# A change to a kernel

A Trainium2 kernel in Tile. Each change is traced through the code before it is run; then its result is given, and at the end why.

## The inputs

From the reference program:

~~~python
D_MODEL = 1024
BATCH = 1
SEQ = 512
DEPTH = 1
CHUNK = 64
Q_BLOCK = 128
N_MEM = 256
HEAD_DIM = 64
A_HEADS = 4
A_QK_DIM = HEAD_DIM
A_V_DIM = 2 * HEAD_DIM
B_HEADS = 8
B_DIM = HEAD_DIM
B_LEFT_CHUNKS = 8
B_BAND = B_LEFT_CHUNKS + 1
REL_CLIP = 128
C_HEADS = 4
C_DIM = 128
D_FF = 2816
ROPE_THETA = 10000.0
EPS = 1e-6
NEG = -1e30
N_BRANCH = 3
A_Q = A_HEADS * 2 * A_QK_DIM
A_V = A_HEADS * A_V_DIM
B_W = B_HEADS * B_DIM
C_W = C_HEADS * C_DIM
BRANCH_W = 512
IN_COLS = 2 * A_Q + A_V + 3 * B_W + C_W
kernel_name = "hybrid_streaming_diff_chunk_mem_layer"
_first_inputs = setup_inputs
_narrow_inputs = setup_inputs
~~~

The reference program's inputs, by name, type and shape:

~~~text
x: float32 [1, 512, 1024]
mem: float32 [1, 256, 1024]
ffn1_norm: float32 [1, 1024]
ffn1_wg: float32 [1, 1024, 2816]
ffn1_wu: float32 [1, 1024, 2816]
ffn1_wd: float32 [1, 2816, 1024]
mix_norm: float32 [1, 1024]
w_in: float32 [1, 1024, 3584]
a_q_norm: float32 [1, 64]
a_k_norm: float32 [1, 64]
a_lambda: float32 [1, 4, 64]
a_sub_norm: float32 [1, 128]
b_q_norm: float32 [1, 64]
b_k_norm: float32 [1, 64]
b_rel_bias: float32 [1, 8, 257]
mem_norm: float32 [1, 1024]
w_mem_kv: float32 [1, 1024, 1024]
c_q_norm: float32 [1, 128]
c_k_norm: float32 [1, 128]
w_gate: float32 [1, 1024, 3072]
b_gate: float32 [1, 3072]
w_branch: float32 [1, 3, 512, 1024]
w_out: float32 [1, 1024, 1024]
ffn2_norm: float32 [1, 1024]
ffn2_wg: float32 [1, 1024, 2816]
ffn2_wu: float32 [1, 1024, 2816]
ffn2_wd: float32 [1, 2816, 1024]
final_norm: float32 [1, 1024]
~~~

## The kernel

This version passes the check below.

~~~python
import math
from contextlib import ExitStack
import numpy as np
import concourse.bass as bass
import concourse.tile as tile
from concourse import mybir
from concourse.masks import make_identity
from concourse._compat import with_exitstack
F32 = mybir.dt.float32
F32R = mybir.dt.float32r
AF = mybir.ActivationFunctionType
ALU = mybir.AluOpType
AX = mybir.AxisListType
PSUM = bass.MemoryType.PSUM
P = 128
D = 1024
S = 512
NT = S // P
ND = D // P
DFF = 2816
NF = DFF // P
NM = 256
NMT = NM // P
EPS = 1e-6
NEG = -1e30
AHEAD = 600
LAMBDA_INIT = 0.8 - 0.6 * math.exp(-0.3 * 0)
C_SCALE = 128 ** -0.5
@with_exitstack
def layer_kernel(ctx: ExitStack, tc: tile.TileContext, a: dict, out: bass.AP):
    nc = tc.nc
    base = ctx.enter_context(tc.tile_pool(name="base", bufs=1))
    pp = ctx.enter_context(tc.tile_pool(name="pp", bufs=1, space=PSUM, reuse_waits="tile"))
    BANKS = {"s": 2, "g": 2, "p": 1, "o": 1, "t": 2}
    def f32(ap):
        return ap.bitcast(F32)
    def bank(tag):
        return pp.tile([P, 512], F32, tag=tag, name="ps_" + tag, bufs=BANKS[tag])
    turn = [0]
    def pair():
        tags = (("s", "s"), ("g", "g"), ("p", "o"))[turn[0] % 3]
        turn[0] += 1
        return [bank(t) for t in tags]
    def buf4k(name):
        return base.tile([P, 1024], F32, tag="raw", name=name, bufs=5)
    def split(raw, hi, lo):
        nc.scalar.copy(out=hi, in_=raw)
        nc.vector.tensor_tensor(out=lo, in0=raw, in1=f32(hi), op=ALU.subtract)
    norm_pool = [None]
    def scratch(name):
        pool, tag, bufs = norm_pool[0]
        return pool.tile([P, 1024], F32, tag=tag, name=name, bufs=bufs)
    def load(src, n):
        raw = buf4k("wraw")[:, :n]
        dst = raw
        if len(src.shape) == 3:
            dst = raw.rearrange("p (a b) -> p a b", a=src.shape[1])
        nc.sync.dma_start(out=dst, in_=src)
        return raw
    def weight(src, n, pool=None, tags=("whi", "wlo"), bufs=4):
        raw = load(src, n)
        hi, lo = ((pool or base).tile([P, 1024], F32R, tag=t, name=t, bufs=bufs)[:, :n] for t in tags)
        split(raw, hi, lo)
        return hi, lo
    def mm3(ps, st, mv, first, last):
        nc.tensor.matmul(ps, lhsT=st[0], rhs=mv[0], start=first, stop=False)
        nc.tensor.matmul(ps, lhsT=st[0], rhs=mv[1], start=False, stop=False)
        return nc.tensor.matmul(ps, lhsT=st[1], rhs=mv[0], start=False, stop=last)
    def tiny(name, n=8, bufs=4):
        return base.tile([P, 8], F32, tag="y_" + name, name=name, bufs=bufs)[:, :n]
    def rsqrt(ms, who=""):
        n = ms.shape[-1]
        rs = tiny("rs" + who, n)
        nc.gpsimd.tensor_tensor(out=rs, in0=ms, in1=mhalf[:, :n], op=ALU.pow)
        return rs
    def rsqrt_mean(ss, n, inv, who):
        ms = tiny("ms" + who, n)
        nc.vector.tensor_scalar(out=ms, in0=ss, scalar1=inv, scalar2=EPS, op0=ALU.mult, op1=ALU.add)
        return rsqrt(ms, who)
    def load_gain(name):
        g = scratch("gain")
        nc.sync.dma_start(out=g, in_=a[name].partition_broadcast(P))
        return g
    def square_half(src, dump, ss):
        nc.scalar.activation(out=dump, in_=src, func=AF.Square, scale=1.0 / 32.0, accum_out=ss)
    def norm_half(xn, src, rs, gain, dh):
        d = slice(dh * 512, dh * 512 + 512)
        nc.vector.scalar_tensor_tensor(out=xn[:, d], in0=src[:, d], scalar=rs, in1=gain[:, d],
                                       op0=ALU.mult, op1=ALU.mult)
    def transpose_half(xn, hh, hl, t, dh):
        ps = bank("t")
        for k in range(4):
            c = (dh * 4 + k) * P
            nc.tensor.transpose(ps[:, k * P:(k + 1) * P], xn[:, c:c + P], ident)
        cols = slice(t * P, (t + 1) * P)
        split(ps.rearrange("p (k t) -> p k t", k=4), hh[:, dh * 4:dh * 4 + 4, cols], hl[:, dh * 4:dh * 4 + 4, cols])
    def norm_T(src, ss, gain, h, t):
        ms = tiny("ms", 1)
        nc.vector.tensor_scalar(out=ms, in0=ss[:, 0:1], scalar1=EPS, scalar2=ss[:, 1:2], op0=ALU.add, op1=ALU.add)
        rs = rsqrt(ms)
        xn = scratch("xn")
        for dh in range(2):
            norm_half(xn, src, rs, gain, dh)
            transpose_half(xn, h[0], h[1], t, dh)
    def rows_T(src, gain, h, t):
        ss = tiny("ss", 2)
        dump = scratch("sq")
        for dh in range(2):
            d = slice(dh * 512, dh * 512 + 512)
            square_half(src[:, d], dump[:, d], ss[:, dh:dh + 1])
        norm_T(src, ss, gain, h, t)
    def new_hT():
        hh = base.tile([P, ND, S], F32R, tag="hh", name="hh")
        hl = base.tile([P, ND, S], F32R, tag="hl", name="hl")
        return hh, hl
    memp = tc.tile_pool(name="memp", bufs=1, reuse_waits="tile")
    mem_pool = memp.__enter__()
    norm_pool[0] = (mem_pool, "norm", 3)
    x_dram = nc.dram_tensor("x_mid", (S, D), F32, kind="Internal").ap()
    x_sb = base.tile([P, NT, D], F32, tag="xy", name="x_sb")
    x_v = a["x"].rearrange("(t p) d -> p t d", p=P)
    for t in range(NT):
        nc.sync.dma_start(out=x_sb[:, t, :], in_=x_v[:, t, :])
        if t == 0:
            gain1 = load_gain("ffn1_norm")
    ident = base.tile([P, P], F32, name="ident")
    make_identity(nc, ident)
    identr = base.tile([P, P], F32R, name="identr")
    nc.vector.tensor_copy(out=identr, in_=ident)
    mhalf = base.tile([P, 8], F32, name="mhalf")
    nc.vector.memset(mhalf, -0.5)
    def add_product(x_sb, stat, nk, w, scale, after=None, rest_tags=None):
        chunks = [(k, min(2, nk - k)) for k in range(0, nk, 2)]
        ntail = 3
        sss = {}
        for dh in range(2):
            d = slice(dh * 512, dh * 512 + 512)
            acc = pair() + pair()
            def chunk(c, *where):
                k0, n = c
                src = w[k0 * P:(k0 + n) * P, d].rearrange("(k p) d -> p k d", p=P)
                return weight(src, n * 512, *where)
            def mms(t, c, wc):
                k0, n = c
                for k in range(n):
                    mm3(acc[t], stat(k0 + k, t), (wc[0][:, k * 512:k * 512 + 512], wc[1][:, k * 512:k * 512 + 512]),
                        k0 + k == 0, k0 + k == nk - 1)
            for c in chunks[:-ntail]:
                wc = chunk(c)
                for t in range(NT):
                    mms(t, c, wc)
            where = [(base, rest_tags, 2)] * 2 + [()] if rest_tags else [()] * ntail
            rest = [(c, chunk(c, *wh)) for c, wh in zip(chunks[-ntail:], where)]
            for t in range(NT):
                for c, wc in rest:
                    mms(t, c, wc)
                nc.vector.scalar_tensor_tensor(out=x_sb[:, t, d], in0=acc[t], scalar=scale, in1=x_sb[:, t, d],
                                               op0=ALU.mult, op1=ALU.add)
                if after:
                    if dh == 0:
                        sss[t] = tiny("sst", 2)
                    square_half(x_sb[:, t, d], acc[t], sss[t][:, dh:dh + 1])
                    if dh == 1:
                        after(t, sss[t])
    def ffn(pre, x_sb, h, after, between=None):
        w1 = a[pre + "_w1"]
        wd = a[pre + "_wd"]
        hh, hl = h
        nf = NF // 2
        with tc.tile_pool(name=pre, bufs=1, reuse_waits="tile") as fp:
            for half in range(2):
                f0 = half * nf
                gt = []
                def up_mm(ps, w, c0, c1):
                    for k in range(ND):
                        o = slice(k * P, (k + 1) * P)
                        mm3(ps[:, c0:c1], (w[0][:, o], w[1][:, o]), (hh[:, k, c0:c1], hl[:, k, c0:c1]),
                            k == 0, k == ND - 1)
                def finish(ps_g, ps_u):
                    sg = fp.tile([P, S], F32, tag="sg", name="sg", bufs=2)
                    nc.scalar.activation(out=sg, in_=ps_g, func=AF.Silu)
                    pr = fp.tile([P, S], F32, tag="pr", name="pr", bufs=2)
                    nc.vector.tensor_tensor(out=pr, in0=sg, in1=ps_u, op=ALU.mult)
                    gh = fp.tile([P, S], F32R, tag="gh", name="gh", bufs=nf)
                    gl = fp.tile([P, S], F32R, tag="gl", name="gl", bufs=nf)
                    split(pr, gh, gl)
                    gt.append((gh, gl))
                ft = 0
                while ft < nf:
                    group = 2 if half == 0 and ft == 0 else 1
                    ws, pss = [], []
                    for i in range(group):
                        ws.append([weight(w1[f0 + ft + i, j], 1024) for j in range(2)])
                        pss.append(pair())
                    for c0, c1 in [(0, 256), (256, 512)] if group == 2 else [(0, 512)]:
                        for i in range(group):
                            for j in range(2):
                                up_mm(pss[i][j], ws[i][j], c0, c1)
                    for i in range(group):
                        finish(*pss[i])
                    ft += group
                def stat(k, t):
                    return tuple(g[:, t * P:(t + 1) * P] for g in gt[k])
                add_product(x_sb, stat, nf, wd[f0 * P:(f0 + nf) * P, :], 0.5, after if half else None)
                if half == 0 and between:
                    between()
    mT = [mem_pool.tile([P, ND, NM], F32R, name=n) for n in ("mh", "ml")]
    def mem_rows():
        gain = load_gain("mem_norm")
        for t in range(NMT):
            mt = scratch("mt")
            nc.sync.dma_start(out=mt, in_=a["mem"][t * P:(t + 1) * P, :])
            rows_T(mt, gain, mT, t)
    h1 = new_hT()
    for t in range(NT):
        rows_T(x_sb[:, t, :], gain1, h1, t)
    mix_in = {}
    def row_mix(t, ss):
        if t == 0:
            mix_in["g"] = load_gain("mix_norm")
            mix_in["h"] = new_hT()
        norm_T(x_sb[:, t, :], ss, mix_in["g"], mix_in["h"], t)
        nc.sync.dma_start(out=x_dram[t * P:(t + 1) * P, :], in_=x_sb[:, t, :])
    ffn("ffn1", x_sb, h1, row_mix, between=mem_rows)
    h2 = mix_in["h"]
    def heads(ap, n):
        return ap.rearrange("p (h d) -> p h d", h=n)
    def rows_product(acc, actT, w, c0, **where):
        for c in range(4):
            wc = weight(w[c * 256:(c + 1) * 256, c0:c0 + 512].rearrange("(k p) n -> p k n", p=P), 1024, **where)
            for t, ps in enumerate(acc):
                for j in range(2):
                    k, o = 2 * c + j, slice(j * 512, j * 512 + 512)
                    mm3(ps, tuple(m[:, k, t * P:(t + 1) * P] for m in actT), (wc[0][:, o], wc[1][:, o]),
                        k == 0, k == ND - 1)
        return acc
    def head_norm(src, dst, sq):
        nh, hd = src.shape[1], src.shape[2]
        nc.scalar.activation(out=sq, in_=src, func=AF.Square)
        ss = tiny("hss", nh)
        nc.vector.tensor_reduce(out=ss, in_=sq, axis=AX.X, op=ALU.add)
        rs = rsqrt_mean(ss, nh, 1.0 / hd, "h")
        nc.vector.tensor_tensor(out=dst, in0=src, in1=rs.unsqueeze(2).broadcast_to([P, nh, hd]), op=ALU.mult)
    def norm4(ps, yn, sq, gain):
        head_norm(heads(ps, 4), heads(yn, 4), heads(sq, 4))
        v = heads(yn, 4)
        nc.vector.tensor_tensor(out=v, in0=v, in1=gain.unsqueeze(1).broadcast_to([P, 4, 128]), op=ALU.mult)
        return yn
    def heads_T(yn, dst, cols):
        ps = bank("t")
        for h in range(4):
            nc.tensor.transpose(ps[:, h * P:(h + 1) * P], yn[:, h * P:(h + 1) * P], ident)
        split(heads(ps, 4), dst[0][:, :, cols], dst[1][:, :, cols])
    mem_w = dict(pool=mem_pool, tags=("mwh", "mwl"), bufs=2)
    gck = mem_pool.tile([P, P], F32, name="gck")
    nc.sync.dma_start(out=gck, in_=a["c_k_norm"].partition_broadcast(P))
    mkT = [base.tile([P, 4, NM], F32R, tag="w4", name=n, bufs=2) for n in ("mkh", "mkl")]
    mk_ps = rows_product([bank("s") for _ in range(NMT)], mT, a["w_mem_kv"], 0, **mem_w)
    for t in range(NMT):
        yn = mem_pool.tile([P, 512], F32, tag="mk", name="mk", bufs=3)
        sq = mem_pool.tile([P, 512], F32, tag="mk", name="mksq", bufs=3)
        heads_T(norm4(mk_ps[t], yn, sq, gck), mkT, slice(t * P, (t + 1) * P))
    mv_ps = rows_product([bank("s") for _ in range(NMT)], mT, a["w_mem_kv"], 512, **mem_w)
    mv = base.tile([P, NMT, 512], F32, tag="kx", name="mv", bufs=2)
    for t in range(NMT):
        nc.scalar.copy(out=mv[:, t, :], in_=mv_ps[t])
    cq_ps = rows_product([bank(t) for t in ("o", "g", "g", "s")], h2, a["w_in"], 3072)
    memp.__exit__(None, None, None)
    norm_pool[0] = (base, "raw", 5)
    y_sb = base.tile([P, ND, S], F32, tag="xy", name="y_sb")
    mix = tc.tile_pool(name="mix", bufs=1, reuse_waits="tile")
    mp = mix.__enter__()
    def bcast(name, src, n):
        g = mp.tile([P, n], F32, name=name)
        nc.sync.dma_start(out=g, in_=src.partition_broadcast(P))
        return g
    gcq = bcast("gcq", a["c_q_norm"], 128)
    gsub = bcast("gsub", a["a_sub_norm"], 128)
    nc.vector.tensor_scalar(out=gsub, in0=gsub, scalar1=1.0 - LAMBDA_INIT, scalar2=None, op0=ALU.mult)
    gb = mp.tile([P, 2, 64], F32, name="gb")
    ga = mp.tile([P, 2, 64], F32, name="ga")
    for g, pre in ((ga, "a"), (gb, "b")):
        nc.sync.dma_start(out=g[:, 0, :], in_=a[pre + "_q_norm"].partition_broadcast(P))
        nc.sync.dma_start(out=g[:, 1, :], in_=a[pre + "_k_norm"].partition_broadcast(P))
        nc.vector.tensor_scalar(out=g[:, 0, :], in0=g[:, 0, :], scalar1=0.125, scalar2=None, op0=ALU.mult)
    cg = mp.tile([P, NT, 2, 64], F32, name="cg")
    sg = mp.tile([P, NT, 2, 64], F32, name="sg")
    rope = a["rope"].rearrange("(t p) c j -> p t c j", p=P)
    for c in range(2):
        nc.sync.dma_start(out=cg[:, :, c, :], in_=rope[:, :, 0, :])
        nc.sync.dma_start(out=sg[:, :, c, :], in_=rope[:, :, 1, :])
        nc.gpsimd.tensor_tensor(out=cg[:, :, c, :], in0=cg[:, :, c, :],
                                in1=ga[:, c, :].unsqueeze(1).broadcast_to([P, NT, 64]), op=ALU.mult)
        for hf in range(2):
            o, i = slice(hf * 32, hf * 32 + 32), slice(32 - hf * 32, 64 - hf * 32)
            nc.gpsimd.tensor_tensor(out=sg[:, :, c, o], in0=sg[:, :, c, o],
                                    in1=ga[:, c, i].unsqueeze(1).broadcast_to([P, NT, 32]), op=ALU.mult)
    la = mp.tile([P, 2, 2, 64], F32, tag="y2", name="la", bufs=2)
    nc.sync.dma_start(out=la, in_=a["a_lambda"].rearrange("(u v) d -> u v d", u=2).partition_broadcast(P))
    lp = mp.tile([P, 2, 64], F32, tag="yb", name="lp", bufs=2)
    nc.vector.tensor_tensor(out=lp, in0=la[:, :, 0, :], in1=la[:, :, 1, :], op=ALU.mult)
    le = mp.tile([P, 4], F32, name="le")
    nc.vector.tensor_reduce(out=le[:, 0:2], in_=lp, axis=AX.X, op=ALU.add)
    nc.scalar.activation(out=le[:, 0:2], in_=le[:, 0:2], func=AF.Exp)
    nlam = le[:, 2:3]
    nc.vector.tensor_scalar(out=nlam, in0=le[:, 1:2], scalar1=-LAMBDA_INIT, scalar2=le[:, 0:1],
                            op0=ALU.add, op1=ALU.subtract)
    hb = mp.tile([P, 24], F32, name="hb")
    with nc.allow_non_contiguous_dma(reason="3072 words, once"):
        nc.sync.dma_start(out=hb, in_=a["b_gate"].rearrange("(n p) -> p n", p=P))
    nc.vector.tensor_scalar(out=hb, in0=hb, scalar1=0.5, scalar2=None, op0=ALU.mult)
    def p_tile(name):
        return mp.tile([P, 512], F32, tag="p", name=name, bufs=4)
    def pT_tile(name):
        return mp.tile([P, 512], F32, tag="pT", name=name, bufs=2)
    def proj_rows(ps, chunks, t, n):
        cols = slice(t * P, (t + 1) * P)
        for k in range(ND):
            w = chunks[k // 2]
            o = slice((k % 2) * n, (k % 2) * n + n)
            mm3(ps[:, :n], (h2[0][:, k, cols], h2[1][:, k, cols]), (w[0][:, o], w[1][:, o]), k == 0, k == ND - 1)
            yield
    def new_oT(name):
        return (mp.tile([P, 4, S], F32R, tag="oh", name=name + "h", bufs=2),
                mp.tile([P, 4, S], F32R, tag="ol", name=name + "l", bufs=2))
    def p_transposed(pt, n):
        ps = bank("t")
        for j in range(n):
            nc.tensor.transpose(ps[:, j * P:(j + 1) * P], pt[:, j * P:(j + 1) * P], ident)
        pT = pT_tile("pT")
        nc.scalar.copy(out=pT[:, :n * P], in_=ps[:, :n * P])
        return pT
    class MemStep:
        cq = new_oT("cq")
        rows = mp.tile([P, NT, 512], F32, tag="qk", name="c_rows", bufs=2)
        def __init__(self, i):
            self.i = i
            self.qs = slice(i * P, (i + 1) * P)
        def proj(self):
            sq = mp.tile([P, 512], F32, tag="gt", name="sq", bufs=2)
            self.yn = norm4(cq_ps[self.i], self.rows[:, self.i, :], sq, gcq)
        def qt(self):
            heads_T(self.yn, self.cq, self.qs)
        def sc(self):
            qs = self.qs
            self.sum = tiny("sum", 4)
            self.pts = []
            for hp in range(2):
                s_ps = bank("g")
                sv = heads(s_ps, 2)
                for j in range(2):
                    h = 2 * hp + j
                    mm3(sv[:, j, :], tuple(v[:, h, qs] for v in self.cq), (mkT[0][:, h, :], mkT[1][:, h, :]), True, True)
                nm = tiny("nm", 2)
                nc.vector.tensor_reduce(out=nm, in_=sv, axis=AX.X, op=ALU.max, negate=True)
                nc.vector.tensor_scalar(out=nm, in0=nm, scalar1=C_SCALE, scalar2=None, op0=ALU.mult)
                pt = p_tile("p")
                for j in range(2):
                    h = 2 * hp + j
                    nc.scalar.activation(out=heads(pt, 2)[:, j, :], in_=sv[:, j, :], func=AF.Exp, scale=C_SCALE,
                                         bias=nm[:, j:j + 1], accum_out=self.sum[:, h:h + 1])
                self.pts.append(pt)
        def pt(self):
            self.pT = [p_transposed(pt, 4) for pt in self.pts]
        def pv(self):
            self.o = bank("s")
            for hp, pT in enumerate(self.pT):
                for j in range(4):
                    h, m = 2 * hp + j // NMT, j % NMT
                    hs = slice(h * P, (h + 1) * P)
                    nc.tensor.matmul(self.o[:, hs], lhsT=pT[:, j * P:(j + 1) * P], rhs=mv[:, m, hs],
                                     start=m == 0, stop=m == NMT - 1)
            nc.vector.reciprocal(out=self.sum, in_=self.sum)
            self.ot_sb = self.rows[:, self.i, :]
            nc.vector.tensor_tensor(out=heads(self.ot_sb, 4), in0=heads(self.o, 4),
                                    in1=self.sum.unsqueeze(2).broadcast_to([P, 4, P]), op=ALU.mult)
        def ot(self):
            ps = bank("t")
            for h in range(4):
                nc.tensor.transpose(ps[:, h * P:(h + 1) * P], self.ot_sb[:, h * P:(h + 1) * P], ident)
            split(heads(ps, 4), oc[0][:, :, self.qs], oc[1][:, :, self.qs])
    class Unit:
        def __init__(self, u):
            self.u, self.isa = u, u < 4
            self.ws = None
        def start(self):
            self.ws = [weight(a["w_u"][self.u, c], 768) for c in range(4)]
            self.qk = mp.tile([P, 4, S], F32R, tag="qk", name="qk", bufs=2)
            self.kx = base.tile([P, 2, S], F32R, tag="kx", name="kx", bufs=2)
            self.v = mp.tile([P, NT, P], F32, tag="vt", name="vt", bufs=2)
            if not self.isa:
                self.wb = base.tile([P, 2, 512], F32, tag="w4", name="wb", bufs=2)
                for c in range(2):
                    nc.sync.dma_start(out=self.wb[:, c, :], in_=a["relb"][(self.u - 4) * 2 + c])
                nc.gpsimd.memset(self.wb[0:64, :, 448:512], NEG)
    class UnitStep:
        def __init__(self, unit, i):
            self.un, self.i = unit, i
            self.qs = slice(i * P, (i + 1) * P)
        def proj(self):
            un, t = self.un, self.i
            if t == 0:
                un.start()
            ps = bank("p")
            yield from proj_rows(ps, un.ws, t, 384)
            with tc.high_priority(offset=AHEAD):
                x = heads(ps[:, 0:256], 4)
                sq = mp.tile([P, 4, 64], F32, tag="squ", name="squ", bufs=2)
                nc.scalar.activation(out=sq, in_=x, func=AF.Square)
                nc.scalar.copy(out=un.v[:, t, :], in_=ps[:, 256:384])
                ss = tiny("hss", 4)
                nc.vector.tensor_reduce(out=ss, in_=sq, axis=AX.X, op=ALU.add)
                rs = rsqrt_mean(ss, 4, 1.0 / 64, "h")
                y2 = mp.tile([P, 4, 64], F32, tag="y2", name="y2", bufs=2)
                xq, y2q = (v.rearrange("p (g c) d -> p g c d", g=2) for v in (x, y2))
                def rep(tab):
                    return tab.unsqueeze(2).broadcast_to([P, 2, 2, tab.shape[-1]])
                if un.isa:
                    yb = mp.tile([P, 4, 64], F32, tag="yb", name="yb", bufs=2)
                    ybq = yb.rearrange("p (g c) d -> p g c d", g=2)
                    for hf in range(2):
                        o, i = slice(hf * 32, hf * 32 + 32), slice(32 - hf * 32, 64 - hf * 32)
                        nc.vector.tensor_tensor(out=ybq[:, :, :, o], in0=xq[:, :, :, i], in1=rep(sg[:, t, :, o]),
                                                op=ALU.mult)
                    nc.vector.tensor_tensor(out=y2q, in0=xq, in1=rep(cg[:, t, :, :]), op=ALU.mult)
                    nc.vector.tensor_tensor(out=y2, in0=y2, in1=yb, op=ALU.add)
                else:
                    nc.vector.tensor_tensor(out=y2q, in0=xq, in1=rep(gb), op=ALU.mult)
                nc.vector.tensor_tensor(out=y2, in0=y2, in1=rs.unsqueeze(2).broadcast_to([P, 4, 64]), op=ALU.mult)
                hl = mp.tile([P, 4, 3, 64], F32R, tag="hl3", name="hl3", bufs=2)
                nc.scalar.copy(out=hl[:, :, 0, :], in_=y2)
                nc.vector.tensor_tensor(out=hl[:, :, 1, :], in0=y2, in1=f32(hl[:, :, 0, :]), op=ALU.subtract)
                nc.scalar.copy(out=hl[:, 2:4, 2, :], in_=y2[:, 2:4, :])
            self.hl = hl
        def qt(self):
            un, hl, qs = self.un, self.hl, self.qs
            p1 = bank("t")
            for c in range(4):
                nc.tensor.transpose(p1[:, c * P:(c + 1) * P].bitcast(F32R),
                                    hl[:, c, 0:2, :].rearrange("p a b -> p (a b)"), identr)
            nc.scalar.copy(out=un.qk[:, :, qs], in_=heads(p1, 4))
            p2 = bank("t")
            for c in range(2):
                nc.tensor.transpose(p2[:, c * P:(c + 1) * P].bitcast(F32R),
                                    hl[:, 2 + c, 1:3, :].rearrange("p a b -> p (a b)"), identr)
            nc.vector.tensor_copy(out=un.kx[:, :, qs], in_=heads(p2[:, 0:256], 2))
        def sc(self):
            un, i, qs = self.un, self.i, self.qs
            nk = (i + 1) * P
            self.pts = []
            self.sum = tiny("sum", 2)
            for c in range(2):
                s_ps = bank("s")
                q = un.qk[:, c, qs]
                for j, k in enumerate((un.qk[:, 2 + c, :nk], un.kx[:, c, :nk])):
                    out_ = s_ps[:, :nk]
                    if i == 0:
                        k, out_ = k.unsqueeze(1).broadcast_to([P, 2, P]), heads(s_ps[:, :256], 2)
                    nc.tensor.matmul(out_, lhsT=q, rhs=k, start=j == 0, stop=j == 1)
                pt = p_tile("p")[:, :nk]
                self.pts.append(pt)
                nm = tiny("nm", 1)
                src = s_ps[:, :nk]
                if un.isa:
                    nc.vector.memset(s_ps[0:64, nk - 64:nk], NEG)
                else:
                    nc.vector.tensor_tensor(out=pt, in0=src, in1=un.wb[:, c, 512 - nk:512], op=ALU.add)
                    src = pt
                nc.vector.tensor_reduce(out=nm, in_=src, axis=AX.X, op=ALU.max, negate=True)
                nc.scalar.activation(out=pt, in_=src, func=AF.Exp, bias=nm, accum_out=self.sum[:, c:c + 1])
            self.rr = tiny("rr", 2)
            nc.vector.reciprocal(out=self.rr, in_=self.sum)
            if un.isa:
                cf = tiny("cf", 1)
                nc.vector.tensor_scalar(out=cf, in0=self.rr[:, 1:2], scalar1=self.sum[:, 0:1], scalar2=nlam,
                                        op0=ALU.mult, op1=ALU.mult)
                p0, p1 = self.pts
                nc.vector.scalar_tensor_tensor(out=p0, in0=p1, scalar=cf, in1=p0, op0=ALU.mult, op1=ALU.add)
                self.pts = [p0]
        def pt(self):
            self.pT = [p_transposed(pt, self.i + 1) for pt in self.pts]
        def pv(self):
            un, i = self.un, self.i
            self.o = o = bank("o")
            for c, pT in enumerate(self.pT):
                vs = slice(0, 128) if un.isa else slice(c * 64, c * 64 + 64)
                for j in range(i + 1):
                    nc.tensor.matmul(o[:, vs], lhsT=pT[:, j * P:(j + 1) * P], rhs=un.v[:, j, vs],
                                     start=j == 0, stop=j == i)
            self.ot_sb = ot = mp.tile([P, P], F32, tag="ot", name="ot", bufs=3)
            o, rr = o[:, 0:P], self.rr
            if un.isa:
                ss = tiny("oss", 1)
                nc.scalar.activation(out=ot, in_=o, func=AF.Square, scale=rr[:, 0:1], accum_out=ss)
                rs = rsqrt_mean(ss, 1, 1.0 / P, "o")
                nc.vector.tensor_tensor(out=rs, in0=rs, in1=rr[:, 0:1], op=ALU.mult)
                nc.vector.scalar_tensor_tensor(out=ot, in0=o, scalar=rs, in1=gsub, op0=ALU.mult, op1=ALU.mult)
            else:
                nc.vector.tensor_tensor(out=heads(ot, 2), in0=heads(o, 2),
                                        in1=rr.unsqueeze(2).broadcast_to([P, 2, 64]), op=ALU.mult)
        def ot(self):
            un = self.un
            ps = self.o[:, P:2 * P]
            nc.tensor.transpose(ps, self.ot_sb, ident)
            split(ps, *(v[:, un.u % 4, self.qs] for v in oTs[un.u // 4]))
    def weight_blocks(src):
        for c in range(src.shape[0]):
            raw = load(src[c], 768)
            hi = mp.tile([P, 768], F32R, tag="fh", name="fh", bufs=2)
            lo = mp.tile([P, 768], F32R, tag="fl", name="fl", bufs=2)
            split(raw, hi, lo)
            for j in range(6):
                yield hi[:, j * P:(j + 1) * P], lo[:, j * P:(j + 1) * P]
    def gate(n, d, ws, dst):
        ps = bank("g")
        for k in range(ND):
            mm3(ps, next(ws), (h2[0][:, k, :], h2[1][:, k, :]), k == 0, k == ND - 1)
            if k == ND - 1:
                nc.scalar.activation(out=dst, in_=ps, func=AF.Tanh, scale=0.5, bias=hb[:, n * ND + d:n * ND + d + 1])
            yield
    def branch(d, ws, oT, g, first, done):
        ps = bank("g")
        for k in range(4):
            mm3(ps, next(ws), tuple(v[:, k, :] for v in oT), k == 0, k == 3)
            if k == 3:
                y = y_sb[:, d, :]
                nc.vector.scalar_tensor_tensor(out=g, in0=g, scalar=1.0, in1=ps, op0=ALU.add, op1=ALU.mult)
                if not first:
                    nc.gpsimd.tensor_tensor(out=y, in0=y, in1=g, op=ALU.add)
                if done:
                    done(d)
            yield
    def gates_first(n):
        ws = weight_blocks(a["w_gf"])
        for d in range(ND):
            yield from gate(n, d, ws, y_sb[:, d, :])
        for d in range(ND):
            yield from branch(d, ws, oc, y_sb[:, d, :], True, None)
    def gate_pieces(n, done=None):
        ws = weight_blocks(a["w_gb"][n])
        for d0 in range(0, ND, 2):
            gts = [mp.tile([P, S], F32, tag="gt", name="gt", bufs=2) for _ in range(2)]
            for j, gt in enumerate(gts):
                yield from gate(n, d0 + j, ws, gt)
            for j, gt in enumerate(gts):
                yield from branch(d0 + j, ws, oTs[n], gt, False, done)
    def advance(gen, n):
        for _ in range(n):
            next(gen, None)
    oc = new_oT("oc")
    oTs = []
    nxt = {"qt": "sc", "sc": "pt", "pt": "pv", "pv": "ot"}
    todo = {(kind, stage): [] for kind in "cu" for stage in ("qt", "sc", "pt", "pv", "ot")}
    def due(kind, stage, most=NT):
        steps = todo[kind, stage][:most]
        del todo[kind, stage][:most]
        for st in steps:
            with tc.high_priority(offset=AHEAD):
                getattr(st, stage)()
            if stage in nxt:
                todo[kind, nxt[stage]].append(st)
    def born(kind, step):
        todo[kind, "qt"].append(step)
    def run_both(step, fill, n):
        pr = step.proj()
        due("c", "sc", most=1)
        advance(pr, 2)
        due("c", "ot")
        advance(pr, 2)
        due("u", "pt")
        advance(pr, 2)
        due("u", "qt")
        if step.i == NT - 1:
            due("c", "sc")
        due("u", "ot")
        advance(pr, 3)
        due("c", "qt", most=2)
        advance(fill, 1)
        due("c", "pt", most=1)
        advance(fill, 1)
        due("u", "sc")
        advance(fill, 1)
        due("u", "pv")
        due("c", "pv")
        advance(fill, n - 3)
        born("u", step)
    def run(step, fill, n):
        pr = step.proj() if step else fill
        due("c", "sc")
        advance(pr, 2)
        due("u", "ot")
        due("c", "ot")
        advance(pr, 2)
        due("u", "pt")
        advance(pr, 2 if step else 1)
        due("u", "qt")
        advance(pr, 3 if step else 0)
        due("c", "pt")
        advance(fill, 1)
        due("u", "sc")
        advance(fill, 1)
        due("u", "pv")
        due("c", "pv")
        advance(fill, n - 2)
        if step:
            born("u", step)
    yT = []
    def y_done(d):
        if d == 0:
            yT.append(new_oT("y"))
        if d == 4:
            yT.append([mp.tile([P, 4, S], F32R, tag="qk", name=n, bufs=2) for n in ("yh", "yl")])
        yh, yl = (v[:, d % 4, :] for v in yT[d // 4])
        nc.scalar.mul(out=yh, in_=y_sb[:, d, :], mul=0.5)
        nc.vector.scalar_tensor_tensor(out=yl, in0=y_sb[:, d, :], scalar=0.5, in1=f32(yh),
                                       op0=ALU.mult, op1=ALU.subtract)
    def fillers():
        yield from gates_first(2)
        yield from gate_pieces(0)
        yield from gate_pieces(1, y_done)
    with tc.manual_schedule(engines={mybir.EngineType.PE}):
        for i in range(NT):
            step = MemStep(i)
            step.proj()
            born("c", step)
        fill = fillers()
        for u in range(8):
            un = Unit(u)
            for i in range(NT):
                if u in (0, 4) and i == 2:
                    oTs.append(new_oT("o" + "ab"[u // 4]))
                if u == 0:
                    run_both(UnitStep(un, i), fill, 6)
                else:
                    run(UnitStep(un, i), fill, 6 if u < 4 else 6)
        for _ in range(3):
            run(None, fill, 2)
        for _ in fill:
            pass
    x_sb = base.tile([P, NT, D], F32, tag="xy", name="x_sb")
    for t in range(NT):
        nc.sync.dma_start(out=x_sb[:, t, :], in_=x_dram[t * P:(t + 1) * P, :])
    ffn_in = {}
    def row_ffn(t, ss):
        if t == 0:
            ffn_in["g"] = load_gain("ffn2_norm")
            ffn_in["h"] = new_hT()
        norm_T(x_sb[:, t, :], ss, ffn_in["g"], ffn_in["h"], t)
    add_product(x_sb, lambda k, t: tuple(v[:, k % 4, t * P:(t + 1) * P] for v in yT[k // 4]), ND, a["w_out"], 1.0,
                row_ffn, rest_tags=("kx", "w4"))
    mix.__exit__(None, None, None)
    gf = []
    def row_out(t, ss):
        if t == 0:
            gf.append(load_gain("final_norm"))
        ms = tiny("ms", 1)
        nc.vector.tensor_scalar(out=ms, in0=ss[:, 0:1], scalar1=EPS, scalar2=ss[:, 1:2], op0=ALU.add, op1=ALU.add)
        rs = rsqrt(ms)
        xn = scratch("xn")
        for dh in range(2):
            d = slice(dh * 512, dh * 512 + 512)
            norm_half(xn, x_sb[:, t, :], rs, gf[0], dh)
            nc.sync.dma_start(out=out[t * P:(t + 1) * P, d], in_=xn[:, d])
    ffn("ffn2", x_sb, ffn_in["h"], row_out)
def _rope_table():
    half = 32
    inv = np.float32(10000.0) ** (-np.arange(half, dtype=np.float32) / np.float32(half))
    ang = np.arange(S, dtype=np.float32)[:, None] * inv.astype(np.float32)[None, :]
    c, s = np.cos(ang).astype(np.float32), np.sin(ang).astype(np.float32)
    return np.ascontiguousarray(np.stack([np.concatenate([c, c], 1), np.concatenate([-s, s], 1)], 1))
def _layout(inputs):
    f = {k: np.asarray(v) for k, v in inputs.items()}
    c = np.ascontiguousarray
    r = {"x": c(f["x"][0]), "mem": c(f["mem"][0]), "rope": _rope_table()}
    for k in ("ffn1_norm", "mix_norm", "a_q_norm", "a_k_norm", "a_lambda", "a_sub_norm", "b_q_norm", "b_k_norm",
              "mem_norm", "w_mem_kv", "c_q_norm", "c_k_norm", "b_gate", "w_out", "ffn2_norm", "final_norm", "w_in",
              "ffn1_wd", "ffn2_wd"):
        r[k] = c(f[k][0])
    for pre in ("ffn1", "ffn2"):
        w = np.stack([f[pre + "_wg"][0], f[pre + "_wu"][0]])
        w = w.reshape(2, ND, P, NF, P).transpose(3, 0, 2, 1, 4)
        r[pre + "_w1"] = c(w).reshape(NF, 2, P, ND * P)
    w = f["w_in"][0][:, :3072].reshape(4, 2, P, 2, 3, 4, P)
    w = w.transpose(3, 5, 0, 2, 1, 4, 6)
    r["w_u"] = c(w).reshape(8, 4, P, 768)
    w = f["w_gate"][0].reshape(ND, P, 3, ND, P).transpose(2, 3, 1, 0, 4)
    b = f["w_branch"][0].reshape(3, 4, P, ND, P).transpose(0, 3, 2, 1, 4)
    pairs = [v[:2].reshape(2, ND // 2, 2, P, -1).transpose(0, 1, 3, 2, 4).reshape(2, ND // 2, P, -1) for v in (w, b)]
    wgb = np.concatenate(pairs, axis=3).reshape(2, ND // 2, P, 4, 768)
    r["w_gb"] = c(wgb.transpose(0, 1, 3, 2, 4)).reshape(2, 2 * ND, P, 768)
    wgf = np.concatenate([v[2].transpose(1, 0, 2, 3).reshape(P, -1) for v in (w, b)], axis=1)
    r["w_gf"] = c(wgf.reshape(P, 2 * ND, 768).transpose(1, 0, 2))
    idx = np.minimum(np.arange(P)[:, None] - np.arange(512)[None, :] + 384, 128) + 128
    r["relb"] = c(f["b_rel_bias"][0][:, idx])
    return r
def kernel(**inputs):
    import concourse.bacc as bacc
    from concourse.bass_utils import run_bass_kernel_spmd
    nc = bacc.Bacc("TRN2", target_bir_lowering=False, num_devices=1, dynamic_dma_scratch_size=1024)
    arrays, aps = {}, {}
    for name, v in _layout(inputs).items():
        arrays[f"in_{name}"] = v
        aps[name] = nc.dram_tensor(f"in_{name}", v.shape, mybir.dt.from_np(v.dtype), kind="ExternalInput").ap()
    out = nc.dram_tensor("out", (S, D), F32, kind="ExternalOutput").ap()
    with tile.TileContext(nc, schedule_with_timeline_sim=True) as tc:
        layer_kernel(tc, aps, out)
    r = run_bass_kernel_spmd(nc, [arrays], core_ids=[0])
    return r.results[0]["out"].reshape(1, S, D)
~~~

## The check

Each version is built for the chip and then run in the instruction-level simulator with its race detector on. The run must end, and the outputs must be finite and agree with the reference within bounds. A version can fail by a data race, a semaphore race, a deadlock, NaN or inf, wrong values, a read of memory that it has not written, or a refusal by the build. The simulator fills memory that was never written with NaN and refuses most reads of bytes that still belong to an earlier tile. Tile gives a tile its slot at its first write; tiles of one tag take their slots in the order in which the code first writes them, while other ready work may be reordered; a deadlock over slots is found when the kernel is built.

## Change 1, to the kernel above

~~~diff
--- before.py
+++ after.py
@@ -342,24 +342,26 @@
         def qt(self):
             heads_T(self.yn, self.cq, self.qs)
         def sc(self):
-            qs = self.qs
-            self.sum = tiny("sum", 4)
+            self.sum = tiny("csum", 4)
             self.pts = []
-            for hp in range(2):
-                s_ps = bank("g")
-                sv = heads(s_ps, 2)
-                for j in range(2):
-                    h = 2 * hp + j
-                    mm3(sv[:, j, :], tuple(v[:, h, qs] for v in self.cq), (mkT[0][:, h, :], mkT[1][:, h, :]), True, True)
-                nm = tiny("nm", 2)
-                nc.vector.tensor_reduce(out=nm, in_=sv, axis=AX.X, op=ALU.max, negate=True)
-                nc.vector.tensor_scalar(out=nm, in0=nm, scalar1=C_SCALE, scalar2=None, op0=ALU.mult)
-                pt = p_tile("p")
-                for j in range(2):
-                    h = 2 * hp + j
-                    nc.scalar.activation(out=heads(pt, 2)[:, j, :], in_=sv[:, j, :], func=AF.Exp, scale=C_SCALE,
-                                         bias=nm[:, j:j + 1], accum_out=self.sum[:, h:h + 1])
-                self.pts.append(pt)
+            self.scores(0)
+        def sc2(self):
+            self.scores(1)
+        def scores(self, hp):
+            s_ps = bank("g")
+            sv = heads(s_ps, 2)
+            for j in range(2):
+                h = 2 * hp + j
+                mm3(sv[:, j, :], tuple(v[:, h, self.qs] for v in self.cq), (mkT[0][:, h, :], mkT[1][:, h, :]), True, True)
+            nm = tiny("nm", 2)
+            nc.vector.tensor_reduce(out=nm, in_=sv, axis=AX.X, op=ALU.max, negate=True)
+            nc.vector.tensor_scalar(out=nm, in0=nm, scalar1=C_SCALE, scalar2=None, op0=ALU.mult)
+            pt = p_tile("p")
+            for j in range(2):
+                h = 2 * hp + j
+                nc.scalar.activation(out=heads(pt, 2)[:, j, :], in_=sv[:, j, :], func=AF.Exp, scale=C_SCALE,
+                                     bias=nm[:, j:j + 1], accum_out=self.sum[:, h:h + 1])
+            self.pts.append(pt)
         def pt(self):
             self.pT = [p_transposed(pt, 4) for pt in self.pts]
         def pv(self):
@@ -549,16 +551,17 @@
             next(gen, None)
     oc = new_oT("oc")
     oTs = []
-    nxt = {"qt": "sc", "sc": "pt", "pt": "pv", "pv": "ot"}
-    todo = {(kind, stage): [] for kind in "cu" for stage in ("qt", "sc", "pt", "pv", "ot")}
+    nxt = {"c": {"qt": "sc", "sc": "sc2", "sc2": "pt", "pt": "pv", "pv": "ot"},
+           "u": {"qt": "sc", "sc": "pt", "pt": "pv", "pv": "ot"}}
+    todo = {(kind, stage): [] for kind in "cu" for stage in ("qt", "sc", "sc2", "pt", "pv", "ot")}
     def due(kind, stage, most=NT):
         steps = todo[kind, stage][:most]
         del todo[kind, stage][:most]
         for st in steps:
             with tc.high_priority(offset=AHEAD):
                 getattr(st, stage)()
-            if stage in nxt:
-                todo[kind, nxt[stage]].append(st)
+            if stage in nxt[kind]:
+                todo[kind, nxt[kind][stage]].append(st)
     def born(kind, step):
         todo[kind, "qt"].append(step)
     def run_both(step, fill, n):
@@ -567,11 +570,10 @@
         advance(pr, 2)
         due("c", "ot")
         advance(pr, 2)
+        due("c", "sc2")
         due("u", "pt")
         advance(pr, 2)
         due("u", "qt")
-        if step.i == NT - 1:
-            due("c", "sc")
         due("u", "ot")
         advance(pr, 3)
         due("c", "qt", most=2)
@@ -590,6 +592,7 @@
         advance(pr, 2)
         due("u", "ot")
         due("c", "ot")
+        due("c", "sc2")
         advance(pr, 2)
         due("u", "pt")
         advance(pr, 2 if step else 1)
~~~

### Trace

1. The diff, hunk by hunk.
 - `MemStep.sc` is split. `sc` keeps half 0, a new `sc2` does half 1, and both call `scores(hp)`. Each takes one `bank("g")` (2 slots), one `p` tile (4 slots) and one `nm`. The sum moves from tag `y_sum` to `y_csum`, [P,8] F32 with 4 slots.
 - `nxt` becomes one table per kind, `todo` gains a `sc2` list, and `due` looks up `nxt[kind]`.
 - `run_both` gains `due("c", "sc2")` before `due("u", "pt")`, and loses `if step.i == NT - 1: due("c", "sc")`, which stood before `due("u", "ot")`.
 - `run` gains `due("c", "sc2")` after `due("c", "ot")`.

2. Stage tables. For "c" the chain is qt, sc, sc2, pt, pv, ot; for "u" it is unchanged. `todo` also makes a ("u","sc2") list, which nothing fills or drains. `due("c","pt")` can only see a step after `sc2`, so `self.pts` has two tiles by then. All four columns of `self.sum` are written (h = 0,1 in `sc`; h = 2,3 in `sc2`) before `reciprocal` in `pv`. No unwritten read here.

3. Space. The new tag adds 4 x 32 = 128 bytes per partition. The persistent pool holds roughly 119 KiB and the mix pool roughly 100 KiB, so a byte sum is due.
 - Base: raw 20480, whi and wlo 32768, hh and hl 32768, xy 16384, w4 8192, kx 8192, ident, identr and mhalf 1056. The tiny tags were 14 x 128 = 1792 (rs, ms, ss, sst, hss, rsh, msh, sum, nm, rr, cf, oss, rso, mso). The sum is 121632, now 121760.
 - Mix: gcq, gsub, gb and ga 2048, cg and sg 4096, y2 and yb 4096, le and hb about 128, p 8192, pT 4096, oh and ol 32768, qk 16384, gt 4096, vt 4096, squ 2048, hl3 6144, ot 1536, fh and fl 12288. The sum is 102016.
 - Together 223776, against 224 KiB = 229376 less the 1024 requested as scratch, 228352. About 4.5 KB is left, so 128 bytes fit.

4. The "c" steps by hand. Before the loop ("c","qt") = [0,1,2,3].
 - u=0, i=0: only `due("c","qt",most=2)` acts; sc = [0,1].
 - i=1: sc(0), sc2(0), then qt(2) and qt(3), giving sc = [1,2,3]; then pt(0), pv(0).
 - i=2: sc(1), ot(0), sc2(1), pt(1), pv(1).
 - i=3: sc(2), ot(1), sc2(2), pt(2), pv(2). With the removed line gone, sc = [3] remains.
 - u=1, i=0 (`run`): sc(3), ot(2), sc2(3), pt(3), pv(3). At i=1: ot(3).
 In the earlier version sc(3) ran at u=0, i=3, ahead of `due("u","ot")`. It now runs one step later.

5. Is `oc` complete before its reader? `fill` advances 6 per step and `gates_first` spends 64 pieces on gates before the first `branch` on `oc`. Piece 65 comes in the eleventh step, u=2, i=2; ot(3) is issued at u=1, i=1. This closes.

6. Do the `g` banks block? At u=0, i=1 `fill` has been advanced 6 times, so one gate (8 pieces) is open and holds one `g` slot. sc(0) takes the other, and sc2(0) takes it again once the two Exp activations have read it. At i=2, 12 pieces leave the second gate open at 4 of 8, the same case. At i=3, 18 pieces leave the third open at 2. At u=1, i=0, 24 pieces are three whole gates and none is open. No cycle here.

7. Do the `p` slots block? At i=1 two go to c0; after pt(0) they are free and the unit's sc(0) takes two. At i=2, c1 needs two: unit 0 keeps p0 until its `pt`, while p1 is freed by `scalar_tensor_tensor`, and c0's two are free. Three live at most before `due("u","pt")`. It closes at i=3 in the same way with c2 and unit step 1.

8. What else did the removed line serve? It ended the reads of `cq`. `cq = new_oT("cq")`, `oc = new_oT("oc")` and `oTs.append(new_oT("o" + "ab"[u // 4]))` share tags `oh` and `ol` with `bufs=2`. First writes come in this order: `cq` in qt(0) at i=0; `oc` in ot(0) at i=2, through `split(heads(ps, 4), oc[0]..., oc[1]...)`; `oTs[0]` third. `oc` is read much later by `branch`, so the third tile can only take the slot of `cq`. That slot is released after every accessor of `cq`, the last of them the matmuls of sc(3) and sc2(3).

9. When is `oTs[0]` first written? Unit step 0 is born at the end of i=0. At i=1 it does qt, sc; at i=2 pt, pv; at i=3 `due("u","ot")` runs ot(0), whose `split(ps, *(v[:, un.u % 4, self.qs] for v in oTs[un.u // 4]))` is that first write. It needs `cq` released, so it needs sc(3) and sc2(3), issued at u=1, i=0.

10. Can TensorE reach sc(3) meanwhile? The block runs under `tc.manual_schedule(engines={mybir.EngineType.PE})`, so TensorE keeps the order of the code. Between unit ot(0) and sc(3) stands `due("u","pv")` of i=3, which runs pv(1): `self.o = o = bank("o")`, with `BANKS` giving "o" one slot. The prior tile of that tag is unit step 0's `o`. Its columns P:2P are the `ps` that ot(0) transposes into and that `split` reads, so the bank is held until that `split` has run.

11. The cycle: pv(1)'s first matmul waits for the `o` bank; the bank waits for `split` of unit ot(0); that `split` waits for the `oh`/`ol` slots of `cq`; those wait for sc(3) and sc2(3) on TensorE; and they stand behind pv(1) on TensorE. Could ScalarE or VectorE reordering break it? No: the copy and the subtract themselves lack their destination slots, and no other slot is coming, since `oc` is held for `branch` from u=2. In the earlier code sc(3) came before unit ot(0) and pv(1), so the slot came free in time.

12. Remaining places. `run(None, ...)` finds the "c" lists empty. `bias=nm[:, j:j + 1]` and `accum_out=self.sum[:, h:h + 1]` are the same operands as before, only under a new tag.

13. Weighing: stage data, space, `g` and `p` close. The cycle of step 11 follows from fixed TensorE order, one `o` slot and two `oh`/`ol` slots, so it holds on every schedule. The forecast is a deadlock over slots, found when the kernel is built.

Verdict before the run: it deadlocks (chance of passing: 4 in 100).

### Result

The version deadlocked.

~~~text
DeadlockException: Deadlock detected!
Tile wb_5395 (needed by I-5396, InstDMACopy from kernel.py::396) is waiting for a slot of tag 'w4' of pool 'base' (bufs=2); all of that tag's slots are held by mkh_2690, mkl_2691.
Tile x_sb_7932 (needed by I-7933, InstDMACopy from kernel.py::645) is waiting for a slot of tag 'xy' of pool 'base' (bufs=1); all of that tag's slots are held by y_sb_3004.
Tile fh_4015 (needed by I-4017, InstTensorCopy from kernel.py::47) is waiting for a slot of tag 'fh' (without tag= or offset=, a tile's tag is its name) of pool 'mix' (bufs=2); all of that tag's slots are held by fh_3649, fh_3873.
Tile oah_3371 (needed by I-3619, InstTensorCopy from kernel.py::47) is waiting for a slot of tag 'oh' of pool 'mix' (bufs=2); all of that tag's slots are held by cqh_3044, och_3047.
Tile pT_3668 (needed by I-3669, InstTensorCopy from kernel.py::331) is waiting for a slot of tag 'pT' (without tag= or offset=, a tile's tag is its name) of pool 'mix' (bufs=2); all of that tag's slots are held by pT_3600, pT_3661.
Tile ps_o_3698 (needed by I-3699, InstMatmult from kernel.py::490) is waiting for a slot of tag 'o' of pool 'pp' (bufs=1); all of that tag's slots are held by ps_o_3517.
Tile whi_4320 (needed by I-4322, InstTensorCopy from kernel.py::47) is waiting for a slot of tag 'whi' (without tag= or offset=, a tile's tag is its name) of pool 'base' (bufs=4); all of that tag's slots are held by whi_3747, whi_3753, whi_3759, whi_3765.
Tile wraw_4330 (needed by I-4331, InstDMACopy from kernel.py::58) is waiting for a slot of tag 'raw' of pool 'base' (bufs=5); all of that tag's slots are held by wraw_4013, wraw_4137, wraw_4259, wraw_4318, wraw_4324.
If the tiles on a line above must be live at the same time, raise bufs= for their tag or give some of them another tag.
  line 708, in kernel: with tile.TileContext(nc, schedule_with_timeline_sim=True) as tc:
~~~

## Trying a fix

Steps 8 to 11 found it. The message matches: `oah_3371` waits for tag 'oh', held by `cqh_3044` and `och_3047`; `ps_o_3698` waits behind `ps_o_3517`. The removed early drain must return for both halves, `sc` and `sc2`, ahead of `due("u", "ot")`.

~~~diff
--- before.py
+++ after.py
@@ -575,4 +575,7 @@
         advance(pr, 2)
         due("u", "qt")
+        if step.i == NT - 1:
+            due("c", "sc")
+            due("c", "sc2")
         due("u", "ot")
         advance(pr, 3)
~~~

Both halves of memory step 3 now stand before the first write of `oTs[0]`, so `cq` releases its slots in time. At i=3 steps 2 and 3 hold all four `p` slots, after `due("u", "pt")` has freed the unit's tile; `pt` of step 2 frees two before `due("u", "sc")`. One `g` bank serves the halves in turn, and no tile is added. The remaining risk is a hidden later fault, which looks small. Chance of passing: 95 in 100.

The patched version passed the check.

The run confirms that the restored drain breaks the ring and uncovers no later fault; the patched version was not run on a chip. The patch cures the fault for the check. It gives up the spacing of memory step 3's two halves; steps 0 to 2 keep theirs. "must return" and "ahead of `due("u", "ot")`" are too strong: by the cycle of step 11, the last reads of `cq` need only stand ahead of `due("u", "pv")` of i=3 on TensorE, so both halves could also stand just after `due("u", "ot")`, which is untested here.

## Why change 1 failed

A tile's slot comes free after its last accessor, for `cq` a reader, and a first write that waits for it must not hold up work ahead of that accessor on an engine kept in code order. The rule comes from the Tile page, the check text and the code; the message confirms the waits for slots. In the earlier kernel `if step.i == NT - 1:` with its `due("c", "sc")` put the last reads of `cq` before `due("u", "ot")`, which protected these tags.

On a chip. The build stops while the instructions are being ordered, so no program exists and nothing reaches a chip.

The trace in hindsight. The cycle was found for its true cause. Step 8 decided it: "the third tile can only take the slot of `cq`", closed by steps 9 to 11 through the one `o` slot; the passing run of the patched version agrees.

Step 12 has one slip on which nothing rests: only the sum has a new tag, while `nm` keeps `y_nm`. The space sums of step 3 recount: 121760 plus 102016 is 223776. That step left out the larger ffn1 phase, where `memp` takes 51712 and the ffn pool 53248, so 226720 bytes in all and about 1,500 left; the 128 bytes still fit. Step 7 checked `p` but left out `pT`, whose wait on `pT_3600` and `pT_3661` is likely part of the same jam.

To carry over. When a change delays the last readers of a tile in a tag with few slots, find the next tile of that tag that can only take its slot, and check that its first write does not block work that stands ahead of those readers on an engine held to code order.
